# A change to a kernel

A Trainium2 kernel in raw Bass. Each change is traced through the code before it is run; then its result is given, and at the end why.

## The inputs

From the reference program:

~~~python
D_MODEL = 1024
BATCH = 1
SEQ = 256
DEPTH = 2
DEC_BATCH = 8
DEC_SEQ = 16
PAST_LEN = 256
CHUNK = 64
N_HEADS = 16
HEAD_DIM = D_MODEL // N_HEADS
D_FF = 2816
CONV_K = 31
N_A = DEPTH // 2
N_B = DEPTH - N_A
N_SUB = 3
ALPHA = float((2 * DEPTH) ** 0.25)
BETA = float((8 * DEPTH) ** -0.25)
Q_BLOCK = 128
LN_EPS = 1e-5
kernel_name = 'yoco_conformer_fox_stream_step'
_drawn_inputs = setup_inputs
def setup_inputs(seed: int = 0) -> dict:
    key = jax.random.key(seed)
    ks = jax.random.split(key, 40)
    n = lambda i, shape, s: jax.random.normal(ks[i], shape, jnp.float32) * s
    D = D_MODEL
    return {
        'x_prompt': n(0, (BATCH, SEQ, D), 1.0),
        'x_sample': n(1, (DEC_BATCH, DEC_SEQ, D), 1.0),
        'cache_conv': n(2, (N_A, DEC_BATCH, CONV_K - 1, D), 0.5),
        'cache_k': n(3, (DEC_BATCH, PAST_LEN, N_HEADS, HEAD_DIM), 1.0),
        'cache_v': n(4, (DEC_BATCH, PAST_LEN, N_HEADS, HEAD_DIM), BETA),
        'cache_logf': jax.nn.log_sigmoid(3.0 + n(5, (DEC_BATCH, PAST_LEN, N_HEADS), 1.0)),
        'c_prompt': n(6, (BATCH, D), 1.0),
        'c_sample': n(7, (DEC_BATCH, D), 1.0),
        'w_ada': n(8, (DEPTH, D, N_SUB * 3 * D), 0.1 * D ** -0.5),
        'b_ada': n(9, (DEPTH, N_SUB * 3 * D), 0.01),
        'ln_g': 1.0 + n(10, (DEPTH, N_SUB, D), 0.01),
        'ln_b': n(11, (DEPTH, N_SUB, D), 0.01),
        'ffn_w_gate': n(12, (DEPTH, 2, D, D_FF), D ** -0.5),
        'ffn_w_up': n(13, (DEPTH, 2, D, D_FF), D ** -0.5),
        'ffn_w_down': n(14, (DEPTH, 2, D_FF, D), BETA * D_FF ** -0.5),
        'pw1_w': n(15, (N_A, D, 2 * D), D ** -0.5),
        'pw1_b': n(16, (N_A, 2 * D), 0.01),
        'dw_w': n(17, (N_A, CONV_K, D), CONV_K ** -0.5),
        'dw_b': n(18, (N_A, D), 0.01),
        'conv_ln_g': 1.0 + n(19, (N_A, D), 0.01),
        'conv_ln_b': n(20, (N_A, D), 0.01),
        'pw2_w': n(21, (N_A, D, D), BETA * D ** -0.5),
        'pw2_b': n(22, (N_A, D), 0.01),
        'w_ada_kv': n(23, (D, 2 * D), 0.1 * D ** -0.5),
        'b_ada_kv': n(24, (2 * D,), 0.01),
        'w_k': n(25, (D, D), D ** -0.5),
        'w_v': n(26, (D, D), BETA * D ** -0.5),
        'w_f': n(27, (D, N_HEADS), D ** -0.5),
        'b_f': jnp.linspace(1.0, 6.0, N_HEADS, dtype=jnp.float32) + n(28, (N_HEADS,), 0.01),
        'w_q': n(29, (N_B, D, D), D ** -0.5),
        'w_o': n(30, (N_B, D, D), BETA * D ** -0.5),
    }
def setup_inputs(seed=0):
    import zlib
    import numpy as np
    out = dict(_drawn_inputs(seed))
    spreads = {}
    factors = {'cache_logf': 8.0,
     'b_ada': 3.721,
     'pw1_b': 5.351,
     'dw_b': 8.0,
     'conv_ln_g': 8.0,
     'conv_ln_b': 8.0,
     'pw2_b': 7.823,
     'b_ada_kv': 3.964}
    for name, (base, spread) in spreads.items():
        noise = np.random.default_rng([zlib.crc32(name.encode()), seed]).standard_normal(out[name].shape)
        drawn = base * np.exp(spread * noise) if base else spread * noise
        out[name] = __import__('jax').numpy.asarray(drawn.astype(out[name].dtype))
    for name, factor in factors.items():
        out[name] = (out[name] * factor).astype(out[name].dtype)
    return out
~~~

## The kernel

This version passes the check below. Parts that the changes do not touch are left out, as marked.

~~~python
from contextlib import ExitStack
import numpy as np
import concourse.bass as bass
from concourse import mybir
F32 = mybir.dt.float32
F32R = mybir.dt.float32r
ALU = mybir.AluOpType
ACT = mybir.ActivationFunctionType
AX = mybir.AxisListType
P = 128
D = 1024
KT = D // P
SEQ = 256
DB, DS = 8, 16
T = SEQ + DB * DS
FF = 2816
FT = FF // P
PAST = 256
H, HD = 16, 64
CK = 31
HIST = CK - 1
QUADS = (CK + 3) // 4
UROW = HIST + SEQ + DB * (HIST + DS)
UW = UROW + 2
UR = UROW - 2
NG = 1 + DB
# ... lines 27 to 29 left out
RING = 4
NB32 = T // 32
DOWN_K = ((0, 8), (8, 7), (15, 7))
FFN_UNITS = 2 * FT + 3 * KT
# ... lines 34 to 37 left out
U_PW2 = U_PW1 + 2 * KT
# ... lines 39 to 42 left out
U_Q = U_FFN2 + FFN_UNITS
U_O = U_Q + KT
# ... lines 45 to 64 left out
N_PAR = PAR["_end"][1]
PARTS = ((0, 1), (1, 1), (2, 2), (4, 2), (6, 2))
C_ID, C_ONES, C_SELH, C_MP, C_MS, C_HEAD = 0, 128, 256, 512, 640, 656
N_CONST = 664
# ... lines 69 to 83 stand in the diff
    for s, places in enumerate(PLACES):
        for kq, place in enumerate(places):
            before = seen.setdefault(place, [])
            uses.append((len(before), before[-1] if before else None))
            before.append(4 * s + kq)
    return uses
PIECE_USES = _piece_uses()
def build_program(nc, W, ADA0, ADA, par_d, con_d, x_d, c_d, conv_d, cw_d, kt_d, v_d, lf_d, wf_d,
                  y_o, kT_o, v_o, lf_o, conv_o, nc_d):
    with ExitStack() as ctx:
        place = [(nc.sbuf_base + 31) // 32 * 32]
        def at(name, shape, offset, dt=F32):
            return nc.alloc_sbuf_tensor_at(name, shape, dt, offset=offset)
# ... lines 97 to 101 left out
        def sem(name):
            return ctx.enter_context(nc.semaphore(name))
        xa = sb("xa", [P, KT, T])
        z = sb("z", [P, KT, T])
        hH = sb("hH", [P, KT, T], F32R)
        hL = sb("hL", [P, KT, T], F32R)
# ... lines 108 to 110 left out
        araw = sb("araw", [P, 2, 2, 512])
        hid = place[0]
        hidH = sb("hidH", [P, FT, T], F32R)
        hidL = sb("hidL", [P, FT, T], F32R)
        BLK = KT * T * 4
# ... lines 116 to 119 left out
        o4 = hid + 4 * KT * UW + 8 * QUADS * P
# ... lines 121 to 130 left out
        hH_off = hH.manual_sbuf_range[0]
        lfA = at("lfA", [H, NCUM], hH_off)
# ... lines 133 to 137 left out
        lf_l = at("lf_l", [H, T], hL_off)
        lf_m = at("lf_m", [H, T], hL_off + 4 * T)
        lf_e = at("lf_e", [H, T], hL_off + 8 * T)
        lf_g = at("lf_g", [H, T], hL_off + 12 * T)
        lf_n = at("lf_n", [H, T], hL_off + 16 * T)
        q32 = at("q32", [P, KT, T], hid)
# ... lines 144 to 153 stand in the diff
        par = sb("par", [P, N_PAR])
        con = sb("con", [P, C_SELH])
        conR = sb("conR", [P, N_ROUND], F32R)
        mods = sb("mods", [P, KT * N_VEC, NG])
# ... lines 158 to 165 left out
        sg = sb("sg", [P, 2, T])
        tmp = sb("tmp", [P, 2, T])
        epS = sb("epS", [P, 2, DB * DS])
        zs = sb("zs", [P, T])
        rstd = sb("rstd", [P, T])
        mS = sb("mS", [P, T])
# ... lines 172 to 174 left out
        sqs = sb("sqs", [P, T])
        eps = sb("eps", [P, 1])
        adaT = sb("adaT", [P, 4, 32])
        qbd = sb("qbd", [P, 2, KT, 2 * DS])
        nmx = sb("nmx", [P, 4, 2])
        rsm = sb("rsm", [P, 4, 2])
        rin = sb("rin", [P, 4, 2])
        mT = at("mT", [P, NB32, 32], zs.manual_sbuf_range[0])
# ... lines 183 to 190 stand in the diff
        sg_off = sg.manual_sbuf_range[0]
        prS = [at("prS0", [P, NK], sg_off), at("prS1", [P, 512], sg_off + 4 * NK), at("prS2", [P, NK], hid + 65536),
# ... lines 193 to 198 stand in the diff
        MEAN, VAR, ADB = bank[6], bank[4], bank[7]
        def pcol(name, c=0, n=1):
            a = PAR[name][0]
            return par[:, bass.ds(a + c, n)]
        par_in, wf_in, con_in, x_in, c_in, convc_in, lf_in, conv_out = (sem(n) for n in (
            "par_in", "wf_in", "con_in", "x_in", "c_in", "convc_in", "lf_in", "conv_out"))
        land_in = [sem(f"land_in{i}") for i in range(FIRST_CHUNKS)]
        w_in = [sem(f"w_in{i}") for i in range(RING)]
# ... lines 207 to 213 stand in the diff
        z_ready = sem("z_ready")
        c_mm, cs_done, xc_done, xcp_done, y0_done = (sem(n) for n in (
            "c_mm", "cs_done", "xc_done", "xcp_done", "y0_done"))
        sq_done, sqs_done, ys_done, mean_ok, var_ok = (sem(n) for n in (
            "sq_done", "sqs_done", "ys_done", "mean_ok", "var_ok"))
        ms_done, sd_done = sem("ms_done"), sem("sd_done")
        vr_done, rs_done, zc_done, zn_done = (sem(n) for n in (
            "vr_done", "rs_done", "zc_done", "zn_done"))
        mt_done, vt_done, m2_done, rc_done = (sem(n) for n in ("mt_done", "vt_done", "m2_done", "rc_done"))
        ab0_done, ab_done, hp_done, hs1_done, hs_done, hh_done, hl_done, xa_done = (sem(n) for n in (
            "ab0_done", "ab_done", "hp_done", "hs1_done", "hs_done", "hh_done", "hl_done", "xa_done"))
        sm_done = sem("sm_done")
        gm_done = sem("gm_done")
        ep1_done = sem("ep1_done")
        sg_done = [sem(f"sg_done{i}") for i in range(4)]
        prod = [sem(f"prod{i}") for i in range(4)]
        hidh = [sem(f"hidh{i}") for i in range(4)]
        hidl = [sem(f"hidl{i}") for i in range(4)]
        hist_ok, sig_done, u_done, cv_mm, convst_ok = (sem(n) for n in (
            "hist_ok", "sig_done", "u_done", "cv_mm", "convst_ok"))
        taps_in = [sem(f"taps_in{i}") for i in range(2)]
        u4_in = [sem(f"u4_in{i}") for i in range(3)]
        silu_done = sem("silu_done")
# ... lines 237 to 245 stand in the diff
        s_mm, nm_done, p_done, ri_done, pn_done, t_mm, pt_done, pv_mm, pv_free = (sem(n) for n in (
            "s_mm", "nm_done", "p_done", "ri_done", "pn_done", "t_mm", "pt_done", "pv_mm", "pv_free"))
        y_done = sem("y_done")
        GATE_VEC = [V_L0 + 2, V_L0 + 5, V_L0 + 8, V_L1 + 2, V_L1 + 5, V_L1 + 8]
        MODS = [(-1, 0, V_L0, False), (0, 1, V_L0 + 3, False), (2, 2, V_L0 + 6, False),
                (3, 3, V_KV, True), (3, 3, V_L1, False), (4, 4, V_L1 + 3, False), (5, 5, V_L1 + 6, False)]
        M_S0, M_S1, M_PW2, M_S2, M_KV, M_S3, M_S4, M_O, M_S5 = range(9)
        FFN_M = [M_S0, M_S2, M_S3, M_S5]
# ... lines 254 to 276 stand in the diff
        def last_in(places, s):
            return eaten(max(4 * b + kq for b in s for kq in range(4) if PLACES[b][kq][0] in places))
        def shifted_rows(queue, d, t):
# ... lines 280 to 282 left out
        block = ctx.enter_context(nc.Block())
        @block.sync
        def _(sp):
# ... lines 286 to 289 left out
            def w_units(n, count, wait=True):
                for j in range(count):
                    w_unit(n + j, j % RING, wait)
            def piece(s, kq):
                place, before = PLACES[s][kq], PIECE_USES[4 * s + kq][1]
                if before is not None and place[:3] == "raw":
                    sp.wait_ge(a_mm, eaten(before))
                sp.dma_start(piece_tile(place), ADA[4 * s + kq]).then_inc(piece_in[place], 16)
            def loop_piece(s, kq):
                sp.wait_ge(a_mm, 4 * s + kq + 1)
                sp.dma_start(araw[:, kq % 2], ADA[4 * s + kq]).then_inc(piece_in[RAW4[kq]], 16)
            def ffn(fi):
                u, (s, n_up, n_down) = FFN_U[fi], FFN_ADA[fi]
# ... lines 303 to 314 stand in the diff
                        w_units(u + 2 * RING + RING * i, RING)
                if fi == 3:
                    with sp.Fori(0, 5) as i:
                        w_units(u + 48 + RING * i, RING)
                    return
                gap = FFN_GAP[fi]
# ... lines 321 to 342 left out
            for p, c in enumerate(FIRST):
                for j in range(2):
                    sp.dma_start(land[:, c, j], ADA0[2 * c + j]).then_inc(land_in[c], 16)
                if p == 1:
                    sp.dma_start(z[:], x_d).then_inc(x_in, 16)
                    w_units(U_FFN0, RING, wait=False)
# ... lines 349 to 355 left out
            def conv_tile(d):
                sp.wait_ge(u_done, 2 + d + 1)
                if d > 2:
                    sp.wait_ge(cv_mm, d - 2)
                for t in range(2):
                    shifted_rows(sp, d, t)
                if d > 1:
                    sp.wait_ge(cv_mm, d - 1)
# ... lines 364 to 368 left out
            for i in range(4):
# ... lines 370 to 373 left out
                if i == 2:
                    piece(B_CONV, 2)
                    piece(B_CONV, 3)
# ... lines 377 to 389 stand in the diff
                piece(B_PW2_GAP[1], kq)
            sp.wait_ge(conv_out, 16)
            for kq in range(4):
                piece(B_PW2_GAP[2], kq)
            ffn(1)
            sp.wait_ge(a_mm, last_in("H", FFN_GAP[1]))
# ... lines 396 to 438 stand in the diff
                sp.wait_ge(pv_mm, AT["s", b - 2] + 1)
# ... lines 440 to 445 stand in the diff
            for s, kq in ((0, 2), (0, 3), (1, 0), (1, 1), (1, 2), (1, 3)):
                piece(B_O_GAP[s], kq)
            ffn(3)
# ... lines 449 to 454 left out
        def _(pool):
            g = nc.gpsimd
            g.memset(qbd[:], 0.0).then_inc(init_pool, 1)
            def center(n, q):
                pool.wait_ge(cs_done, n + 1)
                if q == 2:
                    pool.wait_ge(xa_done, KT * (n + (n == 0)))
                if q == 0:
                    g.tensor_tensor(z[:, 0, :], z[:, 0, :], cS[:], ALU.subtract).then_inc(y0_done, 1)
                else:
                    ks = slice(2 * q, 2 * q + 2)
                    g.tensor_tensor(xa[:, ks, :], xa[:, ks, :], cS[:].unsqueeze(1).to_broadcast([P, 2, T]),
                                    ALU.subtract).then_inc(xcp_done, 1)
            def add_tile(n, k):
                pool.wait_ge(z_ready, 2 + KT * n + k + 1)
                if k == 2:
                    g.tensor_tensor(zs[:], z[:, 1, :], z[:, 2, :], ALU.add).then_inc(ys_done, 1)
                elif k > 2:
                    pool.wait_ge(ys_done, 5 * n + k - 2)
                    g.tensor_tensor(zs[:], zs[:], z[:, k, :], ALU.add).then_inc(ys_done, 1)
            def add_square(n, k):
                pool.wait_ge(sq_done, KT * n + k + 1)
                if k == 1:
                    g.tensor_tensor(sqs[:], sqb[:, 0], sqb[:, 1], ALU.add).then_inc(sqs_done, 1)
                else:
                    pool.wait_ge(sqs_done, 6 * n + k - 1)
                    g.tensor_tensor(sqs[:], sqs[:], sqb[:, k % 2], ALU.add).then_inc(sqs_done, 1)
# ... lines 482 to 487 left out
            def modulate(mi):
# ... lines 489 to 492 left out
                for k0, nk in PARTS:
# ... lines 494 to 500 left out
                    dd = streams(dst[:, ks, SEQ:T])
                    g.tensor_tensor(dd, streams(z[:, ks, SEQ:T]),
                                    over_tokens(Am[:, mi % 2, ks, 1:NG], nk), ALU.mult).then_inc(hs1_done, nk)
# ... lines 504 to 506 left out
            def residual(e):
                for k in range(KT):
                    c = e * KT + k
                    g.tensor_scalar(xa[:, k, :], z[:, k, :], gA[:, c:c + 1], bA[:, c:c + 1],
                                    ALU.mult, ALU.add).then_inc(xa_done, 1)
# ... lines 512 to 518 left out
            g.memset(uF[:, :, UROW:UW], 0.0).then_inc(hist_ok, 1)
# ... lines 520 to 539 left out
            pool.wait_ge(hl_done, 8 * M_KV + 8)
# ... lines 541 to 545 left out
            def block_q(b):
                for hh in range(2):
                    rows = slice(HD * hh, HD * hh + HD)
                    g.tensor_copy(qbd[rows, b % 2, :, DS * hh:DS * hh + DS],
                                  q32[rows, :, SEQ + DS * b:SEQ + DS * b + DS]).then_inc(qbd_done, 1)
                    pool.wait_ge(qbd_done, 2 * b + hh + 1)
            def pair_q(i):
                for hh in range(2):
                    rows = slice(HD * hh, HD * hh + HD)
                    g.tensor_copy(qP[rows, i % 2, hh, :], q32[rows, i, 0:SEQ]).then_inc(qp_done, 1)
                    pool.wait_ge(qp_done, 2 * i + hh + 1)
# ... lines 557 to 574 left out
        def _(act):
            a = nc.scalar
            def refill(n, slot, wait_used=True):
                if wait_used:
                    act.wait_ge(w_used, n - (RING - 1))
                act.wait_ge(w_in[slot], landed(n, slot))
                a.activation(wH[:, slot, :], raw[:, slot, :], ACT.Copy).then_inc(w_hi, 1)
# ... lines 582 to 601 left out
            def split_h(m, mi, src, dst):
                if mi:
                    act.wait_ge(ab_done, mi)
                if mi in (1, 5):
                    act.wait_ge(a_mm, last_in("H", FFN_GAP[mi // 2]))
                for k0, nk in PARTS:
# ... lines 608 to 620 left out
                    a.activation(dst[:, k0:k0 + nk, :], src[:, k0:k0 + nk, :], ACT.Copy).then_inc(hh_done, nk)
                    if mi == 0 and k0 == 1:
                        for n in range(RING):
                            refill(n, n, wait_used=False)
            def ffn(fi):
                u = FFN_U[fi]
                def gate_up(i):
                    for j in range(2):
                        f, n = 2 * i + j, u + 4 * i + 2 * j
                        act.wait_ge(w_used, n + 1)
                        act.wait_ge(prod[fi], f + 1)
                        a.activation(sg[:, j, :], bank[2 * j][:, 0:T], ACT.Silu).then_inc(sg_done[fi], 1)
                        refill(n + RING, 2 * j)
                        refill(n + RING + 1, 2 * j + 1)
                        act.wait_ge(prod[fi], f + 3)
                        a.activation(hidH[:, f, :], tmp[:, j, :], ACT.Copy).then_inc(hidh[fi], 1)
# ... lines 637 to 658 left out
            a.activation(conR[:, P:N_ROUND], conS[:], ACT.Copy).then_inc(conr_done, 1)
# ... lines 660 to 662 left out
            act.wait_ge(hl_done, 8 * M_S1 + 8)
            for d in range(KT):
# ... lines 665 to 674 left out
                if d > 2:
                    act.wait_ge(cv_mm, d - 2)
# ... lines 677 to 685 left out
            act.wait_ge(a_mm, last_in("H", B_CONV_GAP))
            for k0, nk in PARTS:
                act.wait_ge(zn_done, KT * 1 + k0 + nk)
                for k in range(k0, k0 + nk):
                    a.activation(h32[:, k, :], z[:, k, :], ACT.Silu, bias=pcol("cln_b", k),
                                 scale=pcol("cln_g", k)).then_inc(silu_done, 1)
                act.wait_ge(silu_done, k0 + nk)
                a.activation(hH[:, k0:k0 + nk, :], h32[:, k0:k0 + nk, :], ACT.Copy).then_inc(hh_done, nk)
# ... lines 694 to 708 left out
            for i in range(2):
                if i == 1:
                    act.wait_ge(lf_chain, 1)
                    a.activation(lf_e[:], lf_e[:], ACT.Exp, scale=-1.0).then_inc(lfe_done, 1)
                    act.wait_ge(lfe_done, 1)
                    a.activation(lf_g[:], lf_e[:], ACT.Ln, bias=1.0).then_inc(lfg_done, 1)
                for j in range(RING):
                    n = U_K + RING * i + j
# ... lines 717 to 742 stand in the diff
                    b, w = buffer(n, half), width(kind, half)
                    act.wait_ge(nm_done, 2 * n + half + 1)
                    if n >= 2:
                        act.wait_ge(t_mm, 2 * n - 4 + half + 1)
                    for hh in range(2 if kind == "p" else 1):
                        op = a.activation(prS[b][:, hh * w:hh * w + w], bank[b][:, hh * w:hh * w + w], ACT.Exp,
                                          bias=nmx[:, b, hh:hh + 1], accum_out=rsm[:, b, hh:hh + 1])
                    op.then_inc(p_done, 1)
            def evac_t(n):
                kind, _ = JOBS[n]
# ... lines 753 to 771 stand in the diff
                    act.wait_ge(pv_free, NJ)
                a.activation(hH[:, k0:k0 + nk, :], z[:, k0:k0 + nk, :], ACT.Copy).then_inc(hh_done, nk)
            projected(U_O, 5)
            split_h(M_S5, 6, h32, hH)
# ... lines 776 to 783 left out
        def _(dve):
# ... lines 785 to 790 left out
            def refill(n, slot):
                dve.wait_ge(w_hi, n + 1)
                v.tensor_tensor(wL[:, slot, :], raw[:, slot, :], wH[:, slot, :].bitcast(F32), ALU.subtract)\
                    .then_inc(w_lo, 1)
            def modulation(s, bank=ADB):
                dve.wait_ge(a_mm, 4 * s + 6)
# ... lines 797 to 800 left out
                v.tensor_tensor(mods[:, bass.ds(k, 4), :], adaT[:, :, 0:NG],
                                pcol("b_ada", k, 4).unsqueeze(2).to_broadcast([P, 4, NG]), ALU.add).then_inc(a_mod, 1)
            def first_modulation(p):
# ... lines 804 to 810 left out
                v.tensor_tensor(mods[:, k:k + 2, :], adaT[:, 0:2, 0:NG],
                                pcol("b_ada", k, 2).unsqueeze(2).to_broadcast([P, 2, NG]), ALU.add).then_inc(a0_mod, 1)
            def center(n, k0, nk):
                dve.wait_ge(cs_done, n + 1)
                v.tensor_tensor(xa[:, k0:k0 + nk, :], xa[:, k0:k0 + nk, :],
                                cS[:].unsqueeze(1).to_broadcast([P, nk, T]), ALU.subtract).then_inc(xc_done, 1)
            def normalise(n, h=None, gap=(), second=bank[5]):
# ... lines 818 to 822 left out
                def scaled(k0, nk):
                    ks = slice(k0, k0 + nk)
                    dve.wait_ge(zc_done, KT * n + k0 + nk)
                    v.tensor_tensor(z[:, ks, :], z[:, ks, :],
                                    rstd[:].unsqueeze(1).to_broadcast([P, nk, T]), ALU.mult).then_inc(zn_done, nk)
                dve.wait_ge(ms_done, n + 1)
                v.transpose(mT[:].rearrange("p b c -> p (b c)"), mS[:]).then_inc(mt_done, 1)
# ... lines 830 to 835 left out
                v.tensor_tensor(vC[:, 1], vT[:, :, 0], vC[:, 0], ALU.subtract).then_inc(vr_done, 1)
# ... lines 837 to 848 left out
                if h:
                    if gap:
                        dve.wait_ge(a_mm, last_in("HL", gap) if any(PLACES[s][1][0] in "HL" for s in gap) else 2)
# ... lines 852 to 865 left out
            def prepare_first(pair):
# ... lines 867 to 870 left out
                shift, scale = mods[:, 2 * pair:2 * pair + 2, :], mods[:, KT + 2 * pair:KT + 2 * pair + 2, :]
# ... lines 872 to 876 left out
            def prepare(mi):
                _, e, vec, _ = MODS[mi]
                dve.wait_ge(a_mod, 1 + 2 * (vec + 2) - FIRST_CHUNKS // 2)
                shift, scale = mods[:, KT * vec:KT * vec + KT, :], mods[:, KT * vec + KT:KT * vec + 2 * KT, :]
# ... lines 881 to 927 left out
            def ffn(fi):
# ... lines 929 to 952 left out
                dve.wait_ge(xa_done, KT * (r + 1))
                for dd in range(KT):
# ... lines 955 to 966 left out
                    dve.wait_ge(w_used, u + 2 * FT + 3 * dd + 3)
# ... lines 968 to 975 left out
            dve.sem_inc(a_mm, 2)
# ... lines 977 to 980 left out
            for fi in range(4):
                dve.sem_inc(prod[fi], 2)
# ... lines 983 to 997 left out
            def conv_out_tile(d):
                dve.wait_ge(cv_mm, d + 1)
                dve.wait_ge(xa_done, KT + d + 1)
# ... lines 1001 to 1003 left out
                else:
                    dve.wait_ge(cs_done, 2)
                    v.scalar_tensor_tensor(z[:, d, :], acc, b, cS[:], ALU.add, ALU.subtract).then_inc(z_ready, 1)
# ... lines 1007 to 1023 left out
            def projected(u, r, n_ln, with_bias, gap):
                gate(r)
                dve.wait_ge(xa_done, KT * (r + 1))
# ... lines 1027 to 1052 left out
            step(v.tensor_copy(lfS[:, :, PAST:NK], lf_n[:, SEQ:T].rearrange("h (b t) -> h b t", b=DB)))
            one_row = pcol("ln_g", 0)[0:H, :]
            for b in range(DB):
                v.tensor_tensor_scan(lfS[:, b], one_row.to_broadcast([H, NK]), lfS[:, b], 0.0,
                                     ALU.mult, ALU.subtract).then_inc(ncum_done, 1)
# ... lines 1058 to 1069 stand in the diff
                for half in range(2):
                    b, w = buffer(n, half), width(kind, half)
                    dve.wait_ge(s_mm, 2 * n + half + 1)
                    if kind == "p":
# ... lines 1074 to 1078 left out
            def norm(n):
                kind, _ = JOBS[n]
# ... lines 1081 to 1092 left out
            def out(n):
                kind, i = JOBS[n]
                dve.wait_ge(pv_mm, n + 1)
# ... lines 1096 to 1101 left out
            def out_stream(n):
                _, b = JOBS[n]
                dve.wait_ge(turn_mm, b + 1)
                for hh in range(2):
                    rows = slice(HD * hh, HD * hh + HD)
# ... lines 1107 to 1115 stand in the diff
                if n < NJ:
                    row_max(n)
                if 2 <= n < NJ + 2:
# ... lines 1119 to 1126 stand in the diff
            projected(U_O, 4, 5, False, B_O_GAP)
            ffn(3)
        @block.tensor
        def _(pe):
# ... lines 1131 to 1133 left out
            def unit(n, slot, out, movH, movL, k0=0, nk=8, start=True, stop=True, ready=None):
                pe.wait_ge(w_lo, n + 1)
                for k in range(nk):
                    if ready is not None and k % 2 == 0:
                        pe.wait_ge(hl_done, KT * ready + k + 2)
                    for q, (w, m) in enumerate(((wH, movH), (wH, movL), (wL, movH))):
                        op = mm(out, tile_w(w, slot, k), m[:, k0 + k, :],
                                start=start and k == 0 and q == 0, stop=stop and k == nk - 1 and q == 2)
                op.then_inc(w_used, 1)
            def lead(n0, movH, movL, ready, before={}):
# ... lines 1144 to 1148 left out
                for k in range(KT - 2):
                    if k in before:
                        before[k]()
                    if k < 2:
                        pe.wait_ge(hl_done, KT * ready + k + 1)
                    elif k % 2 == 0:
                        pe.wait_ge(hl_done, KT * ready + k + 2)
# ... lines 1156 to 1159 left out
                pe.wait_ge(hl_done, KT * ready + KT)
# ... lines 1161 to 1168 left out
            def ada_piece(kq, tile, bank=ADB):
                for kk in range(2):
                    op = four_blocks(bank, P, tile[:, kk], 2 * kq + kk, kq + kk == 0, kq + kk == 4)
                op.then_inc(a_mm, 1)
            def body_piece(s, kq):
                if kq == 0:
                    pe.wait_ge(a_tv, s + 1)
                pe.wait_ge(piece_in[RAW4[kq]], 16 * PIECE_USES[4 * s + kq][0] + 16)
                ada_piece(kq, araw[:, kq % 2])
            def loop_piece(s, s0, kq):
                if kq == 0:
                    pe.wait_ge(a_tv, s + 1)
                pe.wait_ge(piece_in[RAW4[kq]], 32 * (s - s0) + 16 * PIECE_USES[4 * s0 + kq][0] + 16)
                ada_piece(kq, araw[:, kq % 2])
            def gap_block(n, s, place, second=bank[5]):
# ... lines 1184 to 1188 left out
                for kq, where in enumerate(PLACES[s]):
                    pe.wait_ge(piece_in[where], 16 * PIECE_USES[4 * s + kq][0] + 16)
# ... lines 1191 to 1205 left out
            def ffn(fi):
                u, (s, n_up, n_down) = FFN_U[fi], FFN_ADA[fi]
                m = FFN_M[fi]
                def gate_up(i, block=None, half=0):
                    for j in range(2):
                        f, n = 2 * i + j, u + 4 * i + 2 * j
# ... lines 1212 to 1218 stand in the diff
                if n_up:
                    with pe.Fori(0, n_up) as i:
                        gate_up(2 * i + 1, s + i, 0)
                        gate_up(2 * i + 2, s + i, 1)
                if n_up < 5:
                    with pe.Fori(2 * n_up + 1, 11) as i:
                        gate_up(i)
                for dd in range(KT):
                    pe.wait_ge(z_ready, KT * FFN_LN[fi] + dd + 1)
                    for j, (k0, nk) in enumerate(DOWN_K):
                        n = u + 2 * FT + 3 * dd + j
# ... lines 1230 to 1237 stand in the diff
            pe.wait_ge(con_in, 32)
            pe.wait_ge(cact_ok, 1)
            def first_pair(pair):
# ... lines 1241 to 1252 left out
            def taps(d):
# ... lines 1254 to 1265 left out
                op.then_inc(cv_mm, 1)
            for d in range(KT):
                j, n = d % 2, U_PW1 + 2 * d
                if d == 0:
                    lead(U_PW1, hH, hL, M_S1)
                elif d > 1:
                    pe.wait_ge(u_done, d + 1)
                    unit(n, 2 * j, bank[2 * j][:, 0:T], hH, hL)
# ... lines 1274 to 1280 stand in the diff
            taps(KT - 2)
            taps(KT - 1)
            pe.wait_ge(u_done, 2 + KT)
            stats(1, B_CONV_GAP, bank[3])
# ... lines 1285 to 1297 left out
            pe.wait_ge(a_tv, FFN_GAP[1][2] + 2)
# ... lines 1299 to 1322 left out
            pe.wait_ge(a_tv, FFN_GAP[2][2] + 2)
            pe.wait_ge(conr_done, 1)
            def scores(n):
                kind, i = JOBS[n]
                s = i % 2
                if n == 0:
                    pe.wait_ge(ka_in, 16)
                    pe.wait_ge(ncr_done, 1)
                if n < 2:
                    pe.wait_ge(q_done, 2 * n + 2)
                if kind == "p":
                    pe.wait_ge(qp_done, 2 * i + 2)
                else:
                    pe.wait_ge(ncr_done, 2)
                    pe.wait_ge(sk_in[s], 16 * (i // 2) + 16)
                    pe.wait_ge(qbd_done, 2 * i + 2)
                    if i == 0:
                        pe.wait_ge(kn_in, 16)
                for half in range(2):
# ... lines 1342 to 1360 left out
                    op.then_inc(s_mm, 1)
            def transposes(n):
                kind, _ = JOBS[n]
                for half in range(2):
                    pe.wait_ge(pn_done, 2 * n + half + 1)
                    w = 2 * width(kind, half) if kind == "p" else NK
                    for c0 in range(0, w, P):
                        m = min(P, w - c0)
                        op = nc.tensor.transpose(bank[4 + half][0:m, c0:c0 + P],
                                                 prS[buffer(n, half)][:, c0:c0 + m], ident)
# ... lines 1371 to 1379 stand in the diff
                for half in range(2):
                    pe.wait_ge(pt_done, 2 * n + half + 1)
                    cols = slice(P * half, P * half + P)
                    if kind == "p":
                        for hh in range(2):
                            rows = slice(HD * hh, HD * hh + HD)
# ... lines 1386 to 1398 left out
                op.then_inc(pv_mm, 1)
            def turn(n):
                _, b = JOBS[n]
                pe.wait_ge(pv_free, n + 1)
                pe.wait_ge(turned, b)
                for half in range(2):
# ... lines 1405 to 1413 stand in the diff
                if n >= 3 and JOBS[n - 3][0] == "s":
                    turn(n - 3)
                if 2 <= n < NJ + 2:
# ... lines 1417 to 1424 stand in the diff
    k, n = w.shape[0] // P, w.shape[1] // P
    return w.reshape(k, P, n, P).transpose(2, 1, 0, 3)
def _cols(a):
# ... lines 1428 to 1470 left out
def kernel(**inputs):
# ... lines 1472 to 1497 left out
    arrays = {
# ... lines 1499 to 1505 left out
        "v_d": i["cache_v"].reshape(DB, PAST, D),
        "lf_d": np.ascontiguousarray(i["cache_logf"].transpose(2, 0, 1)),
        "wf_d": np.ascontiguousarray(i["w_f"].reshape(KT, P, H).transpose(1, 0, 2)),
    }
    outs = {"y_o": (P, KT, T), "kT_o": (P, KT, T), "v_o": (T, D), "lf_o": (H, T), "conv_o": (P, KT, HIST * NG)}
# ... lines 1511 to 1517 stand in the diff
        return np.asarray(a).transpose(2, 1, 0).reshape(-1, D)
    y, k, v, lf, cv = rows(r["y_o"]), rows(r["kT_o"]), r["v_o"], r["lf_o"].T, rows(r["conv_o"])
    return (y[:SEQ].reshape(1, SEQ, D), y[SEQ:].reshape(DB, DS, D),
            cv[:HIST].reshape(1, 1, HIST, D),
            k[:SEQ].reshape(1, SEQ, H, HD), v[:SEQ].reshape(1, SEQ, H, HD), lf[:SEQ].reshape(1, SEQ, H),
            cv[HIST:].reshape(1, DB, HIST, D),
            k[SEQ:].reshape(DB, DS, H, HD), v[SEQ:].reshape(DB, DS, H, HD), lf[SEQ:].reshape(DB, DS, H))
~~~

## The check

Each version is built for the chip and then run in the instruction-level simulator with its race detector on. The run must end, and the outputs must be finite and agree with the reference within bounds. A version can fail by a data race, a semaphore race, a deadlock, NaN or inf, wrong values, a read of memory that it has not written, or a refusal by the build. The simulator fills memory that was never written with NaN and refuses most reads of bytes that still belong to an earlier tile.

## Change 1, to the kernel above

~~~diff
--- before.py
+++ after.py
@@ -69,15 +69,17 @@
 R_SELH, R_MP, R_MS, R_HEAD = (P + c - C_SELH for c in (C_SELH, C_MP, C_MS, C_HEAD))
 N_ROUND = P + N_CONST - C_SELH
 NCUM, NCS = DB * NK + SEQ, DB * NK
-JOBS = (("p", 0), ("p", 1), ("p", 2), ("p", 3), ("s", 0), ("p", 4), ("s", 1), ("p", 5), ("s", 2), ("p", 6), ("s", 3),
-        ("p", 7), ("s", 4), ("s", 5), ("s", 6), ("s", 7))
+NCX = H * NCUM // P
+JOBS = (("p", 0), ("p", 1), ("s", 0), ("p", 2), ("s", 1), ("p", 3), ("s", 2), ("p", 4), ("s", 3), ("p", 5), ("s", 4),
+        ("p", 6), ("s", 5), ("p", 7), ("s", 6), ("s", 7))
 NJ = len(JOBS)
 AT = {job: n for n, job in enumerate(JOBS)}
 RAW4 = ("raw0", "raw1", "raw0", "raw1")
 GAP_A, GAP_B = ("raw0", "raw1", "H0", "H1"), ("H2", "L0", "L1", "L2")
+GAP_C = ("C0", "C1", "C2", "C3")
 GAP_E, GAP_D, GAP_F = ("E0", "E1", "E2", "E3"), ("raw0", "raw1", "D0", "D1"), ("D2", "D3", "D4", "D5")
-PLACES = (6 * [RAW4] + [GAP_A, GAP_B, GAP_E] + [RAW4] + [GAP_A, GAP_B] + [GAP_D, GAP_F, GAP_E]
-          + 7 * [RAW4] + [GAP_A, GAP_B, GAP_E] + 6 * [RAW4] + [GAP_A, GAP_B, GAP_E] + [GAP_D, GAP_F])
+PLACES = (6 * [RAW4] + [GAP_A, GAP_B, GAP_E] + [RAW4] + [GAP_A, GAP_B, GAP_C] + [GAP_D, GAP_F, GAP_E]
+          + 6 * [RAW4] + [GAP_A, GAP_B, GAP_E] + 6 * [RAW4] + [GAP_A, GAP_B, GAP_E] + [GAP_D, GAP_F])
 assert len(PLACES) == BLOCKS
 def _piece_uses():
     seen, uses = {}, []
@@ -144,10 +146,9 @@
         KA = at("KA", [P, KT, SEQ], hid + 12288)
         VA = at("VA", [P, 2, D], hid + 20480)
         qP = at("qP", [P, 2, 2, SEQ], hid + 28672)
-        Kn = at("Kn", [P, KT, DB * DS], hH_off + 4096)
+        Kn = at("Kn", [P, KT, DB * DS], araw.manual_sbuf_range[0])
         KTb = at("KTb", [P, 2, KT, PAST], hid + 32768)
         Vb = at("Vb", [P, 2, 2, D], hid + 49152)
-        PTq = at("PTq", [P, 2, 512], hid + 57344)
         PT = at("PT", [P, 2, 512], hH_off + 8192)
         Vn = at("Vn", [DS, 2, D], hL_off)
         assert 65536 + 4 * NK <= 2 * FT * T * 4
@@ -183,8 +184,8 @@
         vT = at("vT", [P, NB32, 32], sqb.manual_sbuf_range[0])
         ncR = at("ncR", [P, NCS + 2 * SEQ], zs.manual_sbuf_range[0])
         ncA = at("ncA", [P, NCS + 2 * SEQ], zs.manual_sbuf_range[0], F32R)
-        lfH = at("lfH", [H, NCUM], zs.manual_sbuf_range[0], F32R)
-        lfL = at("lfL", [H, NCUM], hid + 4 * BLK, F32R)
+        ncX, ncXL = at("ncX", [P, NCX], sqs.manual_sbuf_range[0]), at("ncXL", [P, NCX], rstd.manual_sbuf_range[0])
+        ncXH = at("ncXH", [P, NCX], mS.manual_sbuf_range[0], F32R)
         conS = at("conS", [P, N_CONST - C_SELH], sqb.manual_sbuf_range[0])
         assert zs.manual_sbuf_range[0] + 4 * (NCS + 2 * SEQ) <= eps.manual_sbuf_range[0]
         om = at("om", [P, 2, P], epS.manual_sbuf_range[0])
@@ -193,6 +194,9 @@
                at("prS3", [P, 512], sg_off + 4 * NK + 2048)]
         assert sg_off + 4 * NK + 4096 <= epS.manual_sbuf_range[0]
         assert place[0] <= nc.sbuf_usable_end, place[0] - nc.sbuf_usable_end
+        gap_c = [at(f"gapC{i}", [P, 2, 512], offset) for i, offset in enumerate(
+            (o4 + 48 * UW, hid + 4 * KT * UW, o4, sg.manual_sbuf_range[0]))]
+        assert o4 + 48 * UW + 4096 <= hid + 2 * FT * T * 4 and o4 + 4096 <= hid + 3 * BLK
         ident = con[:, C_ID:C_ID + P]
         ones = con[:, C_ONES:C_ONES + P]
         bank = [ctx.enter_context(nc.psum_tensor(f"bank{i}", [P, 512], F32)) for i in range(8)]
@@ -207,7 +211,7 @@
         w_hi = sem("w_hi")
         w_lo = sem("w_lo")
         w_used = sem("w_used")
-        piece_in = {p: sem(f"{p}_in") for p in ("raw0", "raw1", *GAP_B, *GAP_E, *GAP_F, "H0", "H1", "D0", "D1")}
+        piece_in = {p: sem(f"{p}_in") for p in ("raw0", "raw1", *GAP_B, *GAP_C, *GAP_E, *GAP_F, "H0", "H1", "D0", "D1")}
         a0_mm, a0_tv, a0_mod = (sem(n) for n in ("a0_mm", "a0_tv", "a0_mod"))
         a_mm, a_tv, a_mod = (sem(n) for n in ("a_mm", "a_tv", "a_mod"))
         cact_ok, init_dve, init_pool = sem("cact_ok"), sem("init_dve"), sem("init_pool")
@@ -237,9 +241,9 @@
         kf_done, vs_done, f_mm, lf_chain, lfe_done, lfg_done, ncum_done, lfo_done = (sem(n) for n in (
             "kf_done", "vs_done", "f_mm", "lf_chain", "lfe_done", "lfg_done", "ncum_done", "lfo_done"))
         kv_out, nc_out, fin_out = sem("kv_out"), sem("nc_out"), sem("fin_out")
-        nch_done, ncl_done, conr_done, nc_in, ncr_done = (sem(n) for n in (
-            "nch_done", "ncl_done", "conr_done", "nc_in", "ncr_done"))
-        q_done, qp_done, qbd_done, nc_zero = sem("q_done"), sem("qp_done"), sem("qbd_done"), sem("nc_zero")
+        nch_done, ncl_done, conr_done, ncp_in, ncs_in, ncr_done, ncx_in, ncx_out = (sem(n) for n in (
+            "nch_done", "ncl_done", "conr_done", "ncp_in", "ncs_in", "ncr_done", "ncx_in", "ncx_out"))
+        q_done, qp_done, qbd_done, nc_zero = (sem(n) for n in ("q_done", "qp_done", "qbd_done", "nc_zero"))
         ka_in, va_in, kn_in = sem("ka_in"), sem("va_in"), sem("kn_in")
         sk_in, sv_in = ([sem(f"{n}{i}") for i in range(2)] for n in ("sk_in", "sv_in"))
         turn_mm, turned = sem("turn_mm"), sem("turned")
@@ -254,23 +258,23 @@
         FFN_U = [U_FFN0, U_FFN1, U_FFN2, U_FFN3]
         FFN_LN = [0, 3, 4, 6]
         FFN_SUB = [0, 2, 3, 5]
-        FFN_ADA = [(0, 5, 1), (15, 5, 2), (25, 5, 1), (36, 0, 0)]
+        FFN_ADA = [(0, 5, 1), (16, 5, 1), (25, 5, 1), (36, 0, 0)]
         FFN_GAP = [(6, 7, 8), (22, 23, 24), (31, 32, 33), ()]
-        B_CONV, B_CONV_GAP, B_PW2_GAP, B_O_GAP = 9, (10, 11), (12, 13, 14), (34, 35)
+        B_CONV, B_CONV_GAP, B_PW2_GAP, B_O_GAP = 9, (10, 11, 12), (13, 14, 15), (34, 35)
         def streams(ap):
             return ap.rearrange("p k (b t) -> p k b t", b=DB)
         def width(kind, half):
             return P * (1 + half) if kind == "p" else NK
         def buffer(n, half):
             return 2 * (n % 2) + half
-        def rows_turned(n):
-            return PTq if n < 4 else PT
         def window(ap, q):
             return (ap[:, q:q + SEQ],
                     ap[:, HIST + SEQ:UROW].rearrange("p (b t) -> p b t", b=DB)[:, :, q:q + DS])
         def over_tokens(ap, k):
             return ap.unsqueeze(3).to_broadcast([P, k, DB, DS])
         def piece_tile(place):
+            if place in GAP_C:
+                return gap_c[int(place[-1])][:]
             return piece_at[place[:-1]][:, int(place[-1])]
         def eaten(q):
             return 2 + q + 1
@@ -303,12 +307,19 @@
                 if fi not in (0, 2):
                     w_units(u, RING)
                 w_units(u + RING, RING)
+                if fi == 2:
+                    sp.wait_ge(nch_done, 1)
+                    sp.dma_start(nc_d[0].rearrange("h (g n) -> (h g) n", g=P // H), ncXH[:].bitcast(F32))\
+                        .then_inc(ncx_out, 16)
+                    sp.wait_ge(ncl_done, 1)
+                    sp.dma_start(nc_d[1].rearrange("h (g n) -> (h g) n", g=P // H), ncXL[:]).then_inc(ncx_out, 16)
                 if n_up:
                     with sp.Fori(0, n_up) as i:
                         for half in range(2):
                             for j in range(2):
                                 for k in (2 * j, 2 * j + 1):
                                     w_unit(u + 2 * RING + 8 * i + 4 * half + k, k)
+                            for j in range(2):
                                 loop_piece(s + i, 2 * half + j)
                 if n_up < 5:
                     with sp.Fori(2 * n_up, 10) as i:
@@ -377,13 +388,18 @@
                 elif i == 3:
                     piece(B_CONV_GAP[0], 0)
                     piece(B_CONV_GAP[0], 1)
+                    piece(B_CONV_GAP[2], 0)
             conv_tile(KT - 1)
-            w_units(U_PW2 + RING, RING)
             sp.wait_ge(w_used, U_PW2)
             for s, kq in ((0, 2), (0, 3), (1, 0), (1, 1), (1, 2), (1, 3)):
                 piece(B_CONV_GAP[s], kq)
+            sp.wait_ge(cv_mm, KT - 1)
+            for kq in range(1, 4):
+                piece(B_CONV_GAP[2], kq)
+            w_units(U_PW2 + RING, RING)
             sp.wait_ge(convst_ok, 1)
             sp.dma_start(conv_o, conv_st[:]).then_inc(conv_out, 16)
+            sp.wait_ge(a_mm, last_in("C", B_CONV_GAP))
             for kq in range(4):
                 piece(B_PW2_GAP[0], kq)
             for kq in range(4):
@@ -396,43 +412,43 @@
             sp.dma_start(lfS[:, :, 0:PAST], lf_d).then_inc(lf_in, 16)
             w_units(U_K + RING, 2 * RING)
             sp.wait_ge(ncum_done, NG)
+            sp.dma_start(nc_d[2], lfA[:]).then_inc(nc_out, 16)
             sp.dma_start(lf_o, lf_n[:]).then_inc(lfo_done, 16)
-            sp.wait_ge(nch_done, 1)
-            sp.dma_start(nc_d[0], lfH[:].bitcast(F32)).then_inc(nc_out, 16)
-            sp.wait_ge(ncl_done, 1)
-            sp.dma_start(nc_d[1], lfL[:].bitcast(F32)).then_inc(nc_out, 16)
             w_units(U_V + RING, 2 * RING)
+            sp.wait_ge(nc_out, 16)
+            sp.dma_start(ncX[:], nc_d[2].rearrange("h (g n) -> (h g) n", g=P // H)).then_inc(ncx_in, 16)
             sp.wait_ge(kf_done, KT)
             sp.dma_start(kT_o, kF[:]).then_inc(kv_out, 16)
             sp.wait_ge(vs_done, 6)
             sp.dma_start(v_o.rearrange("(t p) n -> p t n", p=P), vS[:]).then_inc(kv_out, 16)
             ffn(2)
             w_units(U_Q + RING, RING)
-            sp.wait_ge(kv_out, 32)
-            sp.wait_ge(nc_out, 32)
-            sp.wait_ge(hl_done, 8 * M_S4 + 8)
             def stream_k(b):
                 sp.dma_start(KTb[:, b % 2], kt_d[b]).then_inc(sk_in[b % 2], 16)
             def stream_v(b):
                 sp.dma_start(Vb[:, b % 2], v_d[b].rearrange("(t p) n -> p t n", p=P)).then_inc(sv_in[b % 2], 16)
             def new_v(b):
                 sp.dma_start(Vn[:, b % 2], v_o[SEQ + DS * b:SEQ + DS * b + DS, :]).then_inc(sv_in[b % 2], 16)
+            sp.wait_ge(kv_out, 32)
+            sp.dma_start(KA[:], kT_o[:, :, 0:SEQ]).then_inc(ka_in, 16)
+            sp.dma_start(VA[:], v_o[0:SEQ, :].rearrange("(t p) n -> p t n", p=P)).then_inc(va_in, 16)
+            sp.wait_ge(a_mm, last_in("rE", FFN_GAP[2]))
+            sp.dma_start(Kn[:], kT_o[:, :, SEQ:T]).then_inc(kn_in, 16)
+            sp.wait_ge(ncx_out, 32)
             sp.wait_ge(nc_zero, 1)
             sp.dma_start(ncR[0:H, NCS:].rearrange("p (h s) -> p h s", h=2),
-                         nc_d[:, :, NCS:].rearrange("a (k h) s -> (a k) h s", h=2)).then_inc(nc_in, 16)
-            sp.dma_start(KA[:], kT_o[:, :, 0:SEQ]).then_inc(ka_in, 16)
-            sp.dma_start(ncR[0:2 * H, 0:NCS], nc_d[:, :, 0:NCS].rearrange("a h n -> (a h) n")).then_inc(nc_in, 16)
-            sp.dma_start(VA[:], v_o[0:SEQ, :].rearrange("(t p) n -> p t n", p=P)).then_inc(va_in, 16)
+                         nc_d[0:2, :, NCS:].rearrange("a (k h) s -> (a k) h s", h=2)).then_inc(ncp_in, 16)
+            sp.wait_ge(nc_zero, 2)
+            sp.dma_start(ncR[0:2 * H, 0:NCS], nc_d[0:2, :, 0:NCS].rearrange("a h n -> (a h) n")).then_inc(ncs_in, 16)
+            sp.wait_ge(hl_done, 8 * M_S4 + 8)
             stream_k(0)
+            stream_v(0)
+            stream_k(1)
+            stream_v(1)
             w_units(U_O, RING)
-            stream_k(1)
-            sp.dma_start(Vb[:, 0], v_d[0].rearrange("(t p) n -> p t n", p=P)).then_inc(sv_in[0], 16)
             sp.wait_ge(w_used, U_O)
-            sp.dma_start(Kn[:], kT_o[:, :, SEQ:T]).then_inc(kn_in, 16)
             new_v(0)
             new_v(1)
-            sp.wait_ge(pv_mm, 4)
-            stream_v(1)
             for b in range(2, DB):
                 sp.wait_ge(s_mm, 2 * AT["s", b - 2] + 2)
                 stream_k(b)
@@ -440,6 +456,7 @@
                 stream_v(b)
                 new_v(b)
             w_units(U_O + RING, RING)
+            sp.wait_ge(s_mm, 2 * NJ)
             piece(B_O_GAP[0], 0)
             piece(B_O_GAP[0], 1)
             sp.wait_ge(pv_free, NJ)
@@ -717,26 +734,23 @@
                     act.wait_ge(w_used, n + 1)
                     a.activation(kF[:, RING * i + j, :], bank[j][:, 0:T], ACT.Copy).then_inc(kf_done, 1)
                     refill(n + RING, j)
-            act.wait_ge(ncum_done, NG)
-            a.activation(lfH[:], lfA[:], ACT.Copy).then_inc(nch_done, 1)
-            act.wait_ge(ncl_done, 1)
+            act.wait_ge(nc_out, 16)
             split_h(M_S3, 4, kv32, hH)
             for half in range(2):
                 for j in range(RING):
                     n = U_V + RING * half + j
                     refill(n + RING, j)
-                if half == 0:
-                    act.wait_ge(nc_out, 32)
                 for t in range(3):
                     a.activation(vS[:, t, half * 512:(half + 1) * 512], bank[3 * half + t][:, :], ACT.Copy)\
                         .then_inc(vs_done, 1)
+            act.wait_ge(ncx_in, 16)
+            a.activation(ncXH[:], ncX[:], ACT.Copy).then_inc(nch_done, 1)
             act.wait_ge(kv_out, 32)
             ffn(2)
             split_h(M_S4, 5, h32, hH)
             def query(k):
                 act.wait_ge(w_used, U_Q + k + 1)
-                a.activation(q32[:, k, :], bank[min(k, 4) if k < RING else 7][:, 0:T], ACT.Copy, scale=HD ** -0.5)                    .then_inc(q_done, 1)
-                refill(U_Q + k + RING, k % RING)
+                a.activation(q32[:, k, :], bank[k if k < RING else 7 - k % 2][:, 0:T], ACT.Copy, scale=HD ** -0.5)                    .then_inc(q_done, 1)
             def soft(n):
                 kind, i = JOBS[n]
                 for half in range(2):
@@ -753,19 +767,26 @@
                 for half in range(2):
                     w = 2 * width(kind, half) if kind == "p" else 3 * P
                     act.wait_ge(t_mm, 2 * n + half + 1)
-                    a.activation(rows_turned(n)[:, half, 0:w], bank[4 + half][:, 0:w], ACT.Copy).then_inc(pt_done, 1)
-            act.wait_ge(nc_in, 32)
+                    a.activation(PT[:, half, 0:w], bank[4 + half][:, 0:w], ACT.Copy).then_inc(pt_done, 1)
+            for k in range(RING):
+                query(k)
+                refill(U_Q + RING + k, k)
+            act.wait_ge(ncp_in, 16)
             a.activation(ncA[:, NCS:], ncR[:, NCS:], ACT.Copy).then_inc(ncr_done, 1)
-            for k in range(RING + 1):
-                query(k)
-            a.activation(ncA[:, 0:NCS], ncR[:, 0:NCS], ACT.Copy).then_inc(ncr_done, 1)
+            query(RING)
+            query(RING + 1)
             for n in range(NJ + 1):
                 if n < NJ:
                     soft(n)
                 if n > 0:
                     evac_t(n - 1)
-                if RING + 1 + n < KT:
-                    query(RING + 1 + n)
+                if n == 0:
+                    query(RING + 2)
+                    query(RING + 3)
+                    act.wait_ge(ncs_in, 16)
+                    a.activation(ncA[:, 0:NCS], ncR[:, 0:NCS], ACT.Copy).then_inc(ncr_done, 1)
+                if 0 <= n - 4 < RING:
+                    refill(U_O + n - 4, n - 4)
             act.wait_ge(turned, DB)
             for k0, nk in PARTS:
                 if k0 == 4:
@@ -1058,12 +1079,12 @@
             v.tensor_tensor_scan(lfP, one_row.to_broadcast([H, SEQ]), lf_n[:, 0:SEQ], 0.0,
                                  ALU.mult, ALU.subtract).then_inc(ncum_done, 1)
             modulate(4)
-            dve.wait_ge(nch_done, 1)
-            v.tensor_tensor(lfL[:], lfA[:], lfH[:].bitcast(F32), ALU.subtract).then_inc(ncl_done, 1)
             dve.wait_ge(lfo_done, 16)
             rest_h(M_S3, kv32, hH, hL)
             for n in range(U_V + RING, U_FFN2 + RING):
                 refill(n, n % RING)
+            dve.wait_ge(nch_done, 1)
+            v.tensor_tensor(ncXL[:], ncX[:], ncXH[:].bitcast(F32), ALU.subtract).then_inc(ncl_done, 1)
             ffn(2)
             def row_max(n):
                 kind, _ = JOBS[n]
@@ -1107,9 +1128,9 @@
                     src = bank[7][rows, 0:2 * P].rearrange("p (k c) -> p k c", k=KT)
                     op = v.tensor_copy(z[rows, :, SEQ + DS * b:SEQ + DS * b + DS], src[:, :, DS * hh:DS * hh + DS])
                 op.then_inc(turned, 1)
-            dve.wait_ge(xa_done, 5 * KT - 1)
-            v.memset(ncR[:], 0.0).then_inc(nc_zero, 1)
-            for n in range(U_Q + RING, U_O + 1):
+            v.memset(ncR[:, NCS:], 0.0).then_inc(nc_zero, 1)
+            v.memset(ncR[:, 0:NCS], 0.0).then_inc(nc_zero, 1)
+            for n in range(U_Q + RING, U_O):
                 refill(n, n % RING)
             dve.wait_ge(xa_done, 5 * KT)
             for n in range(NJ + 3):
@@ -1119,8 +1140,8 @@
                     out(n - 2)
                 if n < NJ:
                     norm(n)
-                if n < RING - 1:
-                    refill(U_O + n + 1, n + 1)
+                if 0 <= n - 4 < RING:
+                    refill(U_O + n - 4, n - 4)
                 if n >= 3 and JOBS[n - 3][0] == "s":
                     out_stream(n - 3)
             rest_h(M_O, z, hH, hL)
@@ -1212,7 +1233,8 @@
                         pe.wait_ge(prod[fi], f + 1)
                         unit(n, 2 * j, bank[2 * j][:, 0:T], hH, hL)
                         unit(n + 1, 2 * j + 1, bank[2 * j + 1][:, 0:T], hH, hL)
-                        if block is not None:
+                    if block is not None:
+                        for j in range(2):
                             loop_piece(block, s, 2 * half + j)
                 lead(u, hH, hL, m, {0: first_two_pairs, 2: lambda: first_pair(2),
                                     4: lambda: first_pair(3)} if fi == 0 else {})
@@ -1230,8 +1252,9 @@
                         pe.wait_ge(hidl[fi], k0 + nk)
                         unit(n, (3 * dd + j) % RING, bank[4 + dd % 2][:, 0:T], hidH, hidL, k0, nk,
                              start=j == 0, stop=j == 2)
-                        if j > 0 and dd < 2 * n_down:
-                            body_piece(s + n_up + dd // 2, 2 * (dd % 2) + j - 1)
+                        if j == 2 and dd < 2 * n_down:
+                            for half in range(2):
+                                body_piece(s + n_up + dd // 2, 2 * (dd % 2) + half)
                         if j == 0 and dd == 1:
                             shift(FFN_LN[fi])
                 stats(FFN_LN[fi], FFN_GAP[fi])
@@ -1274,7 +1297,8 @@
                     if d == 3:
                         shift(1)
                     unit(n + 1, 2 * j + 1, bank[2 * j + 1][:, 0:T], hH, hL)
-                if 3 <= d < 7:
+                if d in (4, 6):
+                    body_piece(B_CONV, d - 4)
                     body_piece(B_CONV, d - 3)
                 if d > 1:
                     taps(d - 2)
@@ -1371,9 +1395,10 @@
                     op.then_inc(t_mm, 1)
             def values(n):
                 kind, i = JOBS[n]
-                s, turned_p = i % 2, rows_turned(n)
+                s, turned_p = i % 2, PT
                 if n == 0:
                     pe.wait_ge(va_in, 16)
+                    pe.wait_ge(q_done, KT)
                 if kind == "s":
                     pe.wait_ge(sv_in[s], 32 * (i // 2) + 32)
                 pe.wait_ge(pv_free, n)
@@ -1405,9 +1430,11 @@
                     op = nc.tensor.transpose(bank[7][:, P * half:P * half + P], om[:, half, :], ident)
                 op.then_inc(turn_mm, 1)
             def query(k):
-                pe.wait_ge(q_done, k)
-                unit(U_Q + k, k % RING, bank[7][:, 0:T], hH, hL)
+                if k > RING + 1:
+                    pe.wait_ge(q_done, k - 1)
+                unit(U_Q + k, k % RING, bank[7 - k % 2][:, 0:T], hH, hL)
             query(RING)
+            query(RING + 1)
             for n in range(NJ + 3):
                 if n < NJ:
                     scores(n)
@@ -1417,8 +1444,9 @@
                     values(n - 2)
                 if 1 <= n <= NJ:
                     transposes(n - 1)
-                if RING + 1 + n < KT:
-                    query(RING + 1 + n)
+                if n == 0:
+                    query(RING + 2)
+                    query(RING + 3)
             projected(U_O, 5, M_O, B_O_GAP)
             ffn(3)
 def _tiles(w):
@@ -1511,7 +1539,7 @@
     nc = bacc.Bacc("TRN2", target_bir_lowering=False, num_devices=1)
     args = [nc.dram_tensor(n, a.shape, F32, kind="ExternalInput").ap() for n, a in arrays.items()]
     args += [nc.dram_tensor(n, s, F32, kind="ExternalOutput").ap() for n, s in outs.items()]
-    args.append(nc.dram_tensor("nc_d", (2, H, NCUM), F32, kind="Internal").ap())
+    args.append(nc.dram_tensor("nc_d", (3, H, NCUM), F32, kind="Internal").ap())
     build_program(nc, *args)
     r = run(nc, [arrays], core_ids=[0]).results[0]
     def rows(a):
~~~

### Trace

1. Diff in order.
   - `JOBS` is reordered and `NCX` added. `GAP_C` is added, and `PLACES` gains one C block and loses one raw block.
   - `Kn` moves to `araw`; `PTq` is gone. `lfH`/`lfL` become `ncX` (sqs), `ncXL` (rstd) and `ncXH` (mS).
   - `gap_c` tiles are added in hid and sg, with new semaphores `ncp_in`, `ncs_in`, `ncx_in`, `ncx_out`.
   - `FFN_ADA[1]` and the B_* tuples change.
   - SP: nc split stores go into `ffn(2)`, C pieces are loaded, and KA/VA/Kn/ncR loads move earlier.
   - ACT: query banks are 7 and 6, refills are moved, and the nc split changes. DVE: `ncXL`, two memsets, refills.
   - PE: ada pieces come in pairs and queries use banks 7/6. `nc_d` has three planes.

2. Block numbering. New `PLACES`: 6+3+1+3+3+6+3+6+3+2 = 36, as before. Blocks 10-12 are the conv gap, 13-15 the PW2 gap, 16-20 the FFN1 loop, 21 its down block, 22-24 its gap. That is (16,5,1). `PIECE_USES` is recomputed from the list. The indices agree.

3. Do the C tiles overlap live bytes? UW = 656, so 4·8·656 = 20992, and o4 = hid+29184. C1 is hid+20992 (first tap tile if the two start there), C2 is o4, C0 is hid+60672..64768, past three u4 tiles of 16·UW. `sp.wait_ge(cv_mm, KT - 1)` means taps(6) is done; with two tap tiles and three u4 tiles, d=6 is the last user of tile 0 of each, while d=7 uses tile 1. C3 covers sg and 1024 bytes of tmp. `conv_tile(7)` has already waited `u_done` 10, after the sigmoid products. Later pieces into hid wait `last_in("C", B_CONV_GAP)`. The placement lines of some tiles are left out; the printed lines show no clash.

4. Could paired pieces deadlock? In the conv, PE takes pieces 0,1 at d=4 and 2,3 at d=6. SP at i==2 needs piece 1 eaten, which was d=4 before too; at i==3 it needs piece 3, again d=6. In the FFN loop, trip t of SP loads units u+8+4t..+3, then pieces that wait for trip t-1's pieces. PE eats those in gate_up(t), whose units were loaded two trips earlier. The down pieces 0,1 follow j=2 of dd=0; piece 1 was already there. The farthest wait is unchanged.

5. KA and VA are loaded before the old `hl_done` wait. Is hid still read by FFN2's down matmuls? `w_units(U_Q + RING, RING)` comes first; reloading raw for U_Q+7 needs U_Q+3 split (the body of w_unit is left out). ACT's refill of U_Q+3 waits `w_used` U_Q, which is every down unit. KA/VA span hid+12288..28672, past q32. The assertion `o4 + 4096 <= hid + 3 * BLK` suggests the live h32 starts at 36864. KTb and Vb still follow `hl_done`. No fault is shown.

6. Kn in araw holds 4096 bytes, exactly raw0. Its load waits `last_in("rE", FFN_GAP[2])`, which takes in raw and E pieces. The next raw0 load follows `sp.wait_ge(s_mm, 2 * NJ)`, after every score. PT in hH is first written by evac_t(0) at n=1, after ACT evacuated queries 6 and 7, so PE is finished with hH.

7. Query banks: k=4 uses 7, k=5 uses 6, k=6 uses 7 after `q_done` 5, k=7 uses 6 after `q_done` 6. values(0) adds `q_done` KT before bank 6 is reused, and turns in bank 7 come later still. ACT's first soft needs scores(0), which precedes queries 6 and 7 on PE; scores(1) needs `q_done` 4. The stream score at n=2 needs ncr 2, given by ACT at n=0. No cycle shows. Pool's job loop is left out.

8. Ring. ACT and DVE both refill U_Q+4..7, then U_O..U_O+3 at n=4..7, in the same order. At n=4 DVE waits for ACT's iteration 4, after evac_t(3). That needs transposes(3) from norm(3), already done on DVE. Closed.

9. The nc planes. 16·2432/128 = 304 = NCX, so `h (g n) -> (h g) n` with g=8 fits, and 1216 bytes fit in each 1536-byte tile. The store of lfA waits `ncum_done` NG; ACT waits `nc_out` before overwriting hH. The load of ncX waits `nc_out`. ACT writes ncXH after `ncx_in`, DVE writes ncXL after `nch_done`. The final ncR loads wait `ncx_out` 32 and `nc_zero`. DRAM order is good.

10. When are mS and rstd written next? SP issues inside ffn(2): `sp.dma_start(nc_d[0]..., ncXH...)` and the same with ncXL, both reading those tiles, each `.then_inc(ncx_out, 16)`. LayerNorm 4 belongs to this same ffn (`FFN_LN[2]` is 4). It writes mS again (`dve.wait_ge(ms_done, n + 1)` before `v.transpose(..., mS[:])`) and rstd again before `scaled` multiplies by `rstd[:]`. Who waits for `ncx_out` before that?

11. `ncx_out` is a new name, so no untouched line can wait on it. The only wait is SP's `sp.wait_ge(ncx_out, 32)`, after ffn(2), its weights, and the KA, VA and Kn loads. Kn waits for the LayerNorm 4 gap pieces. No ACT, DVE or Pool instruction waits for these stores. `ncl_done` and `nch_done` order the tile's producer before the DMA, not the DMA before the next producer.

12. Does some other semaphore carry it? Later weight DMAs go out on the same SP queue and ACT waits for them. The Trainium skill's DMA page says completion is not FIFO per issuing engine, and names the DMA's own full completion count as the ordering an author has. It also says a strongly ordered increment lands after that engine's earlier writes, so a later 16-engine DMA would physically cover these stores, and FFN2 takes long. A wrong value is thus improbable; a detector that follows semaphores sees an unordered read and write. The surrounding code waits explicitly elsewhere: `lfo_done` on DVE, `kv_out` on ACT, `conv_out` on SP.

13. Does the memset add another? `v.memset(ncR[:, 0:NCS], 0.0)` covers zs, rstd and mS, having dropped its `xa_done` wait, and likewise waits for nothing on `ncx_out`. Pool's residual reads z, gA and bA, so the dropped wait itself harms nothing shown. The memset repeats the conflict of step 11.

14. Weighing: shapes, ring, banks and gap tiles hold on the printed lines. The unordered pair is the DMA read of ncXH/ncXL in mS/rstd against LayerNorm 4's rewrite, present on every schedule as far as semaphores go. A data race report is forecast; the doubt is whether the detector credits order within the SP queue.

Verdict before the run: it fails with a data race (chance of passing: 33 in 100).

### Result

The version passed the check. It also gave the right result on a Trainium2 chip.

## Why change 1 passed

A near version failed with a data race:

~~~text
RaceCondition: Single-core race (core 0)
WRITE(araw_56) without proper synchronization with prior op READ(Kn_85) which is PE instruction #8236, but this WRITE is only synchronized with PE instructions through #8223. The current op is SDMA packets on HWDGE queue of SP (qSPDynamicHW) engines 0,1,2,3,4,5,6,7,8,9,10,11,12,13,14,15 (#529 on engine 0).
Prior Instruction I-11753 :  PE Matmult out=[dt.float32@bank2_set+256:[[512, 32], [1, 16]]] in=[dt.float32@Kn_85_set+112:[[1024, 128], [1, 16]], dt.float32@qbd_114_set+256:[[512, 128], [1, 32]]] start_tensor_calc=False stop_tensor_calc=True tile_size=(128, 32) tile_position=(0, 0) 
[cut]
~~~

From that version to this one:

~~~diff
--- before.py
+++ after.py
@@ -457,4 +457,5 @@
                 new_v(b)
             w_units(U_O + RING, RING)
+            sp.wait_ge(s_mm, 2 * NJ)
             piece(B_O_GAP[0], 0)
             piece(B_O_GAP[0], 1)
~~~

The place that the near version broke is `Kn`, now at `araw.manual_sbuf_range[0]`, 4096 bytes (8·128·4), the same bytes as place `raw0`. The attention scores read it, and `piece(B_O_GAP[0], 0)` later writes `raw0` there. `piece` itself waits only `a_mm`, which orders the write after the previous ada piece and says nothing of the score matmuls. The added `sp.wait_ge(s_mm, 2 * NJ)` closes this: each job increments `s_mm` once per half, so 2·16 = 32 means every score is finished.

The near version lacks only that line. Its message names WRITE(araw_56) by an SP-queue DMA against READ(Kn_85) by PE #8236, with PE ordered only through #8223. That is the late score reading `Kn` with `qbd` into bank2. Apart from `a_mm`, the last printed wait on PE before it, `sp.wait_ge(pv_mm, AT["s", b - 2] + 1)` at b = 7, concerns the values of job ("s", 5), n = 12. PE's loop issues `scores(14)` before `values(12)`, so only the scores of job 15, ("s", 7), are left unordered; the offset 112 = 7·16 in the message is that job's columns of `Kn`.

On the other side, the `Kn` load follows `sp.wait_ge(a_mm, last_in("rE", FFN_GAP[2]))`. The rule, that an aliased buffer's new write must wait for its last reader, is shown by the message; the protecting line is in the code.

The trace in hindsight. Steps 12 to 14 went wrong. Step 10 only states the reuse of mS and rstd and asks who waits, and step 11's "No ACT, DVE or Pool instruction waits for these stores" holds for direct waits on `ncx_out`; the later steps took that missing direct wait as a missing order. The passing run shows that the checker found the stores of `ncXH` and `ncXL` ordered before the later writes of mS and rstd. Likely the order is carried indirectly: after the stores SP issues FFN2 weight loads on the same queue, ACT waits for them through `w_in`, and PE and DVE follow through `w_hi`, `w_lo` and `w_used` before LayerNorm 4. Step 12 saw that chain, noted the strongly ordered increment that lands after that SDMA engine's earlier writes, and still forecast a race. The skill page does not make the issuing queue FIFO, so the pass itself is the evidence here.

Step 13's claim that the memset repeats the conflict falls likewise: the memset comes after ffn(2). Step 14's "unordered pair" and its forecast of a data race fall with them.

Step 6 was right and named the deciding wait, `sp.wait_ge(s_mm, 2 * NJ)`.

To carry over. When a buffer is moved onto bytes that a later DMA refills, check that the refill waits for the new buffer's last reader. Before calling a DMA's read unordered, follow the later transfers on its queue and the waits that consume them.
